# A change to a kernel

A Trainium2 kernel in raw Bass. Each change is traced through the code before it is run; then its result is given, and at the end why.

## The inputs

From the reference program:

~~~python
D_MODEL = 1024
BATCH = 1
SEQ = 256
DEPTH = 2
CHUNK = 64
GDN_HEADS = 8
GDN_DK = 128
GDN_DV = 128
GDN_CONV = 4
GDN_QK = GDN_HEADS * GDN_DK
GDN_V = GDN_HEADS * GDN_DV
GDN_IN = 2 * GDN_QK + 2 * GDN_V + 2 * GDN_HEADS
GDN_DT_MIN = 1e-3
GDN_DT_MAX = 1e-1
S5_GROUP = 16
S5_GROUPS = D_MODEL // S5_GROUP
S5_STATE = 64
S5_DT_MIN = 1e-3
S5_DT_MAX = 1e-1
D_FF = 11 * D_MODEL // 4
N_EXPERTS = 8
TOP_K = 2
D_FF_EXPERT = D_FF // 2
N_EVEN = (DEPTH + 1) // 2
N_ODD = DEPTH // 2
ALPHA = (2 * DEPTH) ** 0.25
BETA_INIT = (8 * DEPTH) ** -0.25
LN_EPS = 1e-5
NORM_EPS = 1e-6
DEPTH_2 = 1
PLE_DIM = 256
CONV_WIDTH = D_MODEL // 2
CONV_HEADS = 8
CONV_K = 3
SGU_WIDTH = D_MODEL // 2
SGU_HEADS = 8
SGU_HEAD_DIM = SGU_WIDTH // SGU_HEADS
CHUNK_2 = 128
MIX_WIDTH = CONV_WIDTH + SGU_WIDTH
IN_PROJ_WIDTH = 3 * CONV_WIDTH + 2 * SGU_WIDTH
N_GROUPS = 4
EXPERTS_PER_GROUP = 8
TOP_K_INNER = 2
D_EXPERT = D_MODEL // 2
EPS = 1e-6
_drawn_inputs = setup_inputs
def setup_inputs(seed=0):
    out = dict(first_inputs(seed))
    for name, value in second_inputs(seed + 1).items():
        if name != "x":
            out[name + "_2"] = value
    return out
def setup_inputs(seed=0):
    import zlib
    import numpy as np
    out = dict(_drawn_inputs(seed))
    spreads = {}
    factors = {'gdn_norm_g': 2.873,
     's5_lam_re': 8.0,
     's5_b_re': 3.083,
     's5_c_re': 3.142,
     'moe_b_router': 8.0,
     'g_sgu_2': 3.185,
     'b_group_2': 6.615,
     'b_router_2': 3.582,
     'g_ple_2': 7.891}
    for name, (base, spread) in spreads.items():
        noise = np.random.default_rng([zlib.crc32(name.encode()), seed]).standard_normal(out[name].shape)
        drawn = base * np.exp(spread * noise) if base else spread * noise
        out[name] = jnp.asarray(drawn.astype(out[name].dtype))
    for name, factor in factors.items():
        out[name] = (out[name] * factor).astype(out[name].dtype)
    return out
~~~

## The kernel

This version passes the check below. Parts that the changes do not touch are left out, as marked.

~~~python
from contextlib import ExitStack
from typing import NamedTuple
import numpy as np
import concourse.bass as bass
from concourse import mybir
F32 = mybir.dt.float32
F32R = mybir.dt.float32r
I32 = mybir.dt.int32
U32 = mybir.dt.uint32
ALU = mybir.AluOpType
ACT = mybir.ActivationFunctionType
AX = mybir.AxisListType
P = 128
SEQ, D = 256, 1024
HALVES, DC = SEQ // P, D // P
# ... lines 16 to 21 left out
PAIRS = S5_GROUPS // 2
STEP = 2
NSTEP = SEQ // STEP
FF_E = 1408
FF_BLOCKS = (4, 4, 3)
EXPERTS, SLOTS1 = 8, 128
# ... lines 28 to 34 left out
UNIT = 4096
RING = 3
NEG = -1e30
# ... lines 38 to 45 left out
        self.sem, self.n = sem, 0
# ... lines 47 to 50 left out
def program(nc, I, out, upto="all"):
    ctx = ExitStack()
    with ctx:
# ... lines 54 to 56 left out
        def sem(name):
            if name not in sems:
                sems[name] = ctx.enter_context(nc.semaphore(name))
            return sems[name]
        xres = sb("xres", [P, HALVES, D])
        consts = sb("consts", [P, 2, P])
        ident, iota = consts[:, 0, :], consts[:, 1, :]
        front = sb("front", [P, UNIT])
        early = front[:, UNIT - 16 * P:].rearrange("p (i c) -> p i c", i=16)
# ... lines 66 to 71 left out
        psum = ctx.enter_context(nc.psum_tensor("psum", [P, 8, 512], F32))
        bank = [psum[:, i, :] for i in range(8)]
# ... lines 74 to 107 left out
        s5_d = cs(DC)
        ln_cols = cs(2, DC)
        w_ln = cs(2, DC, EXPERTS)
        sums_ln = cs(2, EXPERTS)
        idx_u = sb("idx_u", [P, HALVES, 8], U32)
        w_r1, b_r1 = cs(DC, EXPERTS), cs(EXPERTS)
# ... lines 114 to 117 left out
        with nc.sbuf_tensor("sb_ring", [P, RING, UNIT], F32) as ring, \
                nc.sbuf_tensor("sb_xT", [P, DC, SEQ], F32) as xT, \
                nc.sbuf_tensor("sb_lnp", [P, 2, D], F32) as lnp, \
                nc.sbuf_tensor("sb_work", [P, WORK], F32) as work:
            pass
        ring_r = sb("ring_r", [P, RING, UNIT], F32R)
        xT_r = sb("xT_r", [P, DC, SEQ], F32R)
        lnp_r = sb("lnp_r", [P, 2, D], F32R)
        with nc.sbuf_tensor("sb_below_k0", [P, K0_AT], F32), \
                nc.sbuf_tensor("sb_k0_r", [P, D], F32R) as k0_r, \
                nc.sbuf_tensor("sb_below_ffn", [P, FFN_R_AT - K0_AT - D], F32), \
                nc.sbuf_tensor("sb_ffn_r", [P, 3 * D + 2 * SEQ], F32R) as ffn_r:
            pass
        with nc.sbuf_tensor("sb_below_gx", [P, GX_AT], F32), \
                nc.sbuf_tensor("sb_gx_r", [P, 4 * D], F32R) as gx_r, \
                nc.sbuf_tensor("sb_below_gw", [P, GW_AT - GX_AT - 4 * D], F32), \
                nc.sbuf_tensor("sb_gw_r", [P, 3, D], F32R) as gw_r:
# ... lines 135 to 162 left out
        with nc.sbuf_tensor("sb_spare", [P, UNIT], F32) as spare:
            pass
        s5_in_high = sb("s5_in_high", [P, 4, D], F32R)
        def bc(ap, axis, n):
            a = ap.unsqueeze(axis)
            shape = list(a.shape)
            shape[axis] = n
            return a.to_broadcast(shape)
# ... lines 171 to 187 left out
        def mm(o, lhsT, rhs, start=True, stop=True, **kw):
            return nc.tensor.matmul(o, lhsT, rhs, start=start, stop=stop, **kw)
# ... lines 190 to 214 left out
        def dn_high(act, p):
# ... lines 216 to 221 left out
            act.activation(dn_buffer(p), dn_piece(ring, p), ACT.Copy).then_inc(sem("dense_high"), 1)
# ... lines 223 to 225 left out
             .then_inc(sem("dense_low"), 1)
        def dn_columns_tensor(pe, p, o, xh, xlo):
            pe.wait_ge(sem("dense_low"), p + 1)
# ... lines 229 to 235 left out
            pe.wait_ge(sem("dense_low"), p + 1)
# ... lines 237 to 338 left out
        S = cw(HEADS, P)
# ... lines 340 to 373 left out
        def gd_high(act, s):
# ... lines 375 to 387 left out
            act.activation(gd_buffer(s), gd_piece(ring, s), ACT.Copy).then_inc(sem("gdn_high"), 1)
# ... lines 389 to 599 left out
        def gdn_scalar(act):
            act.dma_start(conv_w, I["conv_w"]).then_inc(sem("first_loaded"), 16)
            act.wait_ge(sem("first_loaded"), 32)
            act.activation(gxh[:, :, :], xT[:, :, :], ACT.Copy).then_inc(sem("gdn_high"), 1)
# ... lines 604 to 621 left out
            act.activation(a_log, a_log, ACT.Exp).then_inc(sem("gates_act"), 1)
# ... lines 623 to 633 left out
            act.activation(eg[:, :, :], gc[:, :, :], ACT.Exp).then_inc(sem("gates_act"), 1)
            act.activation(kd_s[:, :, :], kd_s[:, :, :], ACT.Exp).then_inc(sem("gates_act"), 1)
            act.activation(s_scale[:, :, :], bank[0][:, 64:96].rearrange("p (n h) -> p n h", n=2 * HALVES),
                           ACT.Exp).then_inc(sem("gates_act"), 1)
# ... lines 638 to 651 left out
            for G in range(NGRP):
                act.wait_ge(sem("decay_arg"), HD * (G + 1))
                act.activation(grp(DTo, G), grp(DTo, G), ACT.Exp).then_inc(sem("decay_done"), 1)
            for g in range(6 * NGRP):
# ... lines 656 to 658 left out
                act.activation(grp(Wo, g % NGRP), bank_own(g % 2), ACT.Copy).then_inc(sem("w_evac"), 1)
            for G in range(NGRP):
                act.wait_ge(sem("wt_ps"), G + 1)
                act.activation(grp(wT, G).rearrange("p i (c t) -> p c i t", c=2), wt_ps(G), ACT.Copy).then_inc(sem("wt_done"), 1)
# ... lines 663 to 682 left out
        def gdn_vector(v):
# ... lines 684 to 734 left out
            v.tensor_copy(gBo[:, :, :], bc(g_t.rearrange("p a b -> p (a b)"), 2, CHUNK)).then_inc(sem("gates_vector"), 1)
            v.tensor_copy(kbBo[:, :, :], bc(kb_s.rearrange("p a b -> p (a b)"), 2, CHUNK)).then_inc(sem("gates_vector"), 1)
# ... lines 737 to 743 left out
            def masked(m, G):
# ... lines 745 to 748 left out
                v.tensor_tensor(grp(A_levels[m % 2], G), grp(LTo, G), bc(lvl[m], 1, HD), ALU.mult).then_inc(sem("a_done"), 1)
# ... lines 750 to 773 left out
            for m in range(6):
                for G in range(NGRP):
                    g = NGRP * m + G
                    idb = bc(ident_own, 1, HD)
# ... lines 778 to 813 left out
            for n in range(2 * HALVES):
# ... lines 815 to 823 left out
                for b in range(2):
# ... lines 825 to 827 left out
                    else:
                        v.wait_ge(sem("qs_ps"), 2 * (n - 1) + b + 1)
                        v.tensor_tensor(o_rows[rows, j, :], bank3(2 + b)[rows], bc(eg[rows, h, HD * b:HD * b + HD], 2, P),
# ... lines 831 to 855 left out
            def x_low(h):
                for q in range(2):
                    o = (slice(None), slice(4 * q, 4 * q + 4), slice(h * P, (h + 1) * P))
                    v.wait_ge(sem("xT_ready"), 2 * h + q + 1)
                    v.tensor_tensor(xl[o], bank3(2 * h + q), xT_r[o].bitcast(F32), ALU.subtract).then_inc(sem("xl_ready"), 1)
# ... lines 861 to 870 left out
        def gdn_gpsimd(g):
            g.wait_ge(sem("z_done"), 4)
            g.wait_ge(sem("small_loaded"), 16 * NLOADS)
            for h in range(HALVES):
                z_h = zs[:, h, :].rearrange("p (e d) -> p e d", e=HEADS)
                g.tensor_tensor(z_h, z_h, bc(norm_g, 1, HEADS), ALU.mult).then_inc(sem("zg_done"), 1)
# ... lines 877 to 881 left out
        y0re = fw(PAIRS, 32)
        y0im = fw(PAIRS, 32)
        y1re = fw(PAIRS, 32)
        y1im = fw(PAIRS, 32)
        k0 = fw(DC, P)
        s5_phase_at = fw.at
        cosT = fw(PAIRS, NSTEP)
        sinT = fw(PAIRS, NSTEP)
        uT = fw(DC, SEQ)
        s5_hid = fw(DC, SEQ)
        rot_r, rot_i, pw_r, pw_i, decay2 = (fw(PAIRS) for _ in range(5))
        s5_tmp_at = fw.at
        NP2 = DC * S5_STATE + PAIRS
        fp = Carver(work, s5_tmp_at, WORK)
        lam_re, lam_im, dt, lr, th, rho, kk_, sn, ar, ai, t0 = (fp(NP2) for _ in range(11))
        t1 = spare[:, 3 * D:3 * D + NP2]
        fp(512)
        bbar_r, bbar_i = fp(PAIRS, 32), fp(PAIRS, 32)
        cc_ = Carver(work, s5_phase_at, s5_phase_at + 2 * PAIRS * NSTEP)
        b1_re, b1_im, m1 = cc_(PAIRS, 32), cc_(PAIRS, 32), cc_(PAIRS, 32)
        b2_re, b2_im, br_, bi_, m2, abr, abi = (cc_(DC, S5_STATE) for _ in range(7))
        assert K0_AT == DC * 4 * P + 4 * PAIRS * 32 and FFN_R_AT == K0_AT + D + 2 * PAIRS * NSTEP
# ... lines 904 to 907 left out
        ff_silu = [s5_hid[:, 6 + i, :] for i in range(2)]
        FF_ORDER = []
# ... lines 910 to 913 left out
        FF_PIECES = len(FF_ORDER)
# ... lines 915 to 921 left out
        PI_LO = float(np.nextafter(np.float32(np.pi), np.float32(0)))
# ... lines 923 to 933 left out
        FF_LAST = FF_PIECES - 2
# ... lines 935 to 939 left out
        def ffn_tensor(pe):
            for s, (kind, b, c) in enumerate(FF_ORDER[:FF_LAST]):
# ... lines 942 to 955 left out
                else:
# ... lines 957 to 959 left out
                    for k in range(DC):
                        mm(o, wh_[:, k, :], xT_r[:, k, :], k == 0, False)
                        mm(o, wl_[:, k, :], xT_r[:, k, :], False, False)
                        ins = mm(o, wh_[:, k, :], xl[:, k, :], False, k == DC - 1)
                ins.then_inc(sem("ffn_used"), 1)
            for h in range(HALVES):
                t = slice(h * P, (h + 1) * P)
                for s in range(FF_LAST, FF_PIECES):
                    f = NCH - FF_PIECES + s
# ... lines 969 to 978 left out
                ins.then_inc(sem("ffn_used"), 1)
        def ffn_scalar(act):
            for s in range(FF_PIECES + 5):
                if s < FF_PIECES:
                    unit_ready(act, ff_unit(s))
                    if s >= 3:
                        act.wait_ge(sem("ffn_used"), s - 2)
                    act.activation(ff_buffer(s), ff_piece(ring, s), ACT.Copy).then_inc(sem("ffn_high"), 1)
                if 0 <= s - 3 < FF_PIECES and FF_ORDER[s - 3][0] == "g":
                    kind, b, c = FF_ORDER[s - 3]
                    f = ff_chunk(b, c)
                    act.wait_ge(sem("ffn_used"), s - 1)
# ... lines 991 to 993 left out
                if 0 <= s - 4 < FF_PIECES and FF_ORDER[s - 4][0] == "g":
                    kind, b, c = FF_ORDER[s - 4]
                    f = ff_chunk(b, c)
                    act.wait_ge(sem("ffn_mul"), f + 1)
                    if f >= 3:
                        act.wait_ge(sem("ffn_used"), FF_ORDER.index(("d",) + ff_bc(f - 3)) + 1)
# ... lines 1000 to 1011 stand in the diff
            for p in range(3):
                dn_high(act, D_S5IN + p)
            norm_scalar(act, 1)
            turn_evacuate(act, 1, None, xT_r)
# ... lines 1016 to 1021 left out
        def ffn_vector(v):
            for s in range(FF_PIECES + 5):
                if 0 <= s - 4 < FF_PIECES and FF_ORDER[s - 4][0] == "g":
# ... lines 1025 to 1028 left out
                if s < FF_PIECES:
# ... lines 1030 to 1032 left out
                if 0 <= s - 4 < FF_PIECES and FF_ORDER[s - 4][0] == "g":
# ... lines 1034 to 1040 left out
            for h in range(HALVES):
                v.wait_ge(sem("ffn_used"), FF_LAST + h + 1)
# ... lines 1043 to 1047 left out
            for h in range(HALVES):
                for q in range(2):
                    o = (slice(None), slice(4 * q, 4 * q + 4), slice(h * P, (h + 1) * P))
                    v.wait_ge(sem("xT_ready"), 4 + 2 * h + q + 1)
                    v.tensor_tensor(s5_x_low[o], bank3(2 * h + q), xT_r[o].bitcast(F32), ALU.subtract)\
                     .then_inc(sem("xl_ready"), 1)
            dn_low(v, D_S5IN + 2)
            for s in range(FF_PIECES + 5, FF_PIECES + 8):
# ... lines 1056 to 1060 left out
        def s5_prepare(v, s):
# ... lines 1062 to 1064 left out
                return t[:, l2].rearrange("p (q s) -> p q s", q=DC)
            def st1(t):
                return bc(t[:, st], 2, 32)
            def masked(j, t, g2):
# ... lines 1069 to 1076 stand in the diff
                dve_link(v, v.tensor_scalar(kk_, kk_, MAGIC, None, ALU.subtract))
                dve_link(v, v.scalar_tensor_tensor(th, kk_, -C1, th, ALU.mult, ALU.add))
# ... lines 1079 to 1085 stand in the diff
                dve_link(v, v.tensor_tensor(kk_, kk_, t1, ALU.add))
            if s == 8:
                dve_link(v, v.reciprocal(kk_, kk_))
# ... lines 1089 to 1095 stand in the diff
                dve_link(v, v.tensor_tensor(t1[:, st], t0[:, st], t0[:, st], ALU.mult))
                dve_link(v, v.tensor_tensor(rot_r, sn[:, st], sn[:, st], ALU.mult))
                dve_link(v, v.tensor_tensor(rot_r, t1[:, st], rot_r, ALU.subtract))
                dve_link(v, v.tensor_tensor(t1[:, st], t0[:, st], sn[:, st], ALU.mult))
                dve_link(v, v.tensor_scalar(rot_i, t1[:, st], 2.0, None, ALU.mult))
            if s == 13:
                v.tensor_tensor(ar, rho, t0, ALU.mult)
                v.tensor_tensor(ai, rho, sn, ALU.mult)
                dve_link(v, v.tensor_tensor(decay2, rho[:, st], rho[:, st], ALU.mult))
            if s == 14:
                dve_link(v, v.tensor_scalar(t0, ar, 1.0, None, ALU.subtract))
                v.tensor_tensor(rho, t0, lam_re, ALU.mult)
                dve_link(v, v.tensor_tensor(t1, ai, lam_im, ALU.mult))
            if s == 15:
                dve_link(v, v.tensor_tensor(rho, rho, t1, ALU.add))
                v.tensor_tensor(sn, ai, lam_re, ALU.mult)
# ... lines 1112 to 1160 left out
            def square():
                sq_t = t0[:, 0:PAIRS]
# ... lines 1163 to 1167 left out
            def turn(m, lo, hi, part, first=0, n=PAIRS):
                i, a, o = slice(first, first + n), slice(lo, hi), slice(m + lo, m + hi)
                tmp = work[:, s5_tmp_at:s5_tmp_at + n * (hi - lo)].rearrange("p (a m) -> p a m", a=n)
                p_r, p_i = bc(pw_r[:, i], 2, hi - lo), bc(pw_i[:, i], 2, hi - lo)
# ... lines 1172 to 1190 left out
            if s == 49:
                square()
            for i in range(8):
                if s == (50, 52, 54, 56, 58, FF_PIECES + 5, FF_PIECES + 6, FF_PIECES + 7)[i]:
# ... lines 1195 to 1207 stand in the diff
            for q in range(DC):
                o = bank[6 + q // 4][:, (q % 4) * P:(q % 4 + 1) * P]
                def flat(t):
                    return t[:, PQ * q:PQ * (q + 1), :].rearrange("p a b -> p (a b)")
                mm(o, flat(bbar_r), flat(y0re), True, False)
                ins = mm(o, flat(bbar_i), flat(y0im), False, True)
                if q % 4 == 3:
                    ins.then_inc(sem("k0_ps"), 1)
        def s5_tensor(pe):
            def projected(c):
                if c >= 2:
                    pe.wait_ge(sem("s5_u_done"), c - 1)
                dn_columns_tensor(pe, D_S5IN + c, bank[c % 2][:, 0:SEQ], xT_r, s5_x_low)
            def driven(q):
# ... lines 1222 to 1224 left out
                for ri in range(2):
                    for s in range(STEP):
                        for i in range(PQ):
                            r = slice(32 * i, 32 * i + 32)
                            ins = mm(s5_in()[:, i, ri, :],
                                     bt[r, q, 2 * s + ri, :], uT[r, q, s::STEP], s == 0, s == STEP - 1)
                ins.then_inc(sem("s5_in_ps"), 1)
# ... lines 1232 to 1241 stand in the diff
                    for i in range(PQ):
                        mm(yb[32 * i:32 * i + 32, :, 1], y0[:, PQ * z + i, :], hh[:, i, :], False, False, skip_group_check=True)
                    for i in range(PQ):
                        ins = mm(yb[32 * i:32 * i + 32, 1:, 0], y1[:, PQ * z + i, :], hh[:, i, 0:NSTEP - 1], False, True,
                                 skip_group_check=True)
                ins.then_inc(sem("s5_y_ps"), 1)
# ... lines 1248 to 1256 left out
            pe.wait_ge(sem("ln_scaled"), 1)
            for m in range(2):
                for k in range(DC):
                    mm(bank[0][:, EXPERTS * m:EXPERTS * (m + 1)], ones, w_ln[:, m, k, :], k == 0, k == DC - 1)
            for z in range(DC - 3, DC):
                read_out(z)
            def turned(h, q):
                pe.wait_ge(sem("glu_summed"), 2 * q + h + 1)
                for c in range(4):
                    ins = pe.transpose(bank[2 * q + h][:, c * P:(c + 1) * P],
                                       xres[:, h, 512 * q + c * P:512 * q + (c + 1) * P], ident)
                ins.then_inc(sem("turned"), 1)
            def logits(h, q):
                pe.wait_ge(sem("xT_ready"), 4 * TSTAGE[2] + 2 * q + h + 1)
                for k in range(4 * q, 4 * q + 4):
                    ins = mm(bank[h][:, 0:EXPERTS], sums_T[:, k, h * P:(h + 1) * P], w_ln[:, 0, k, :], k == 0, k == DC - 1)
                if q == 1:
                    ins.then_inc(sem("logits_ps"), 1)
            def last_rows(h):
                t = slice(h * P, (h + 1) * P)
                for i in range(1, 4):
                    p = D_GLU + 12 + i
                    if h == 0:
                        pe.wait_ge(sem("dense_low"), p + 1)
                    wh_, wl_ = dn_buffer(p), dn_piece(ring_r, p)
                    for k in range(2):
                        kk = 2 * i + k
                        mm(bank[6 + h][:, :], xT_r[:, kk, t], wh_[:, k, :], False, False)
# ... lines 1285 to 1291 stand in the diff
                    dn_rows_tensor(pe, D_GLU + 4 * j + i, (bank[2 * j][:, :], bank[2 * j + 1][:, :]), xT_r, hid_low)
            last_rows(0)
            turned(0, 0)
            turned(1, 0)
# ... lines 1296 to 1299 left out
            logits(0, 1)
            turned(1, 1)
            logits(1, 1)
            awake(6, 4)
# ... lines 1304 to 1310 stand in the diff
                act.activation(uT[:, c, :], bank[c % 2][:, 0:SEQ], ACT.Copy).then_inc(sem("s5_u_done"), 1)
            for q in range(DC):
                if q == DC - 1:
# ... lines 1314 to 1322 stand in the diff
                act.wait_ge(sem("dense_used"), D_GLU + (8, 14 + 2 * h)[j])
                if j > 0:
                    act.wait_ge(sem("glu_done"), h + 1)
                act.activation(glu_s[:, h, :], bank[4 * j + 2 + h][:, :], ACT.Sigmoid).then_inc(sem("glu_sig"), 1)
            def evacuated(h, q):
                act.wait_ge(sem("turned"), 4 * TSTAGE[2] + 2 * q + h + 1)
                act.activation(sums_T[:, 4 * q:4 * q + 4, h * P:(h + 1) * P], bank3(2 * q + h), ACT.Copy).then_inc(sem("xT_ready"), 1)
# ... lines 1330 to 1338 left out
            evacuated(1, 0)
            gate(1, 1)
            evacuated(0, 1)
            norm_root(act, 2, 0)
# ... lines 1343 to 1348 stand in the diff
                v_re, v_im = s5_in()[:, :, 0, :], s5_in()[:, :, 1, :]
                cq, sq_ = cosT[:, PQ * q:PQ * (q + 1), :], sinT[:, PQ * q:PQ * (q + 1), :]
                v.wait_ge(sem("s5_in_ps"), q + 1)
                if q >= 2:
                    v.wait_ge(sem("s5_post"), q - 1)
                v.tensor_tensor(B[:, 0], v_re, cq, ALU.mult)
                v.tensor_tensor(B[:, 1], v_im, sq_, ALU.mult)
                v.tensor_tensor(B[:, 2], v_im, cq, ALU.mult)
                v.tensor_tensor(B[:, 3], v_re, sq_, ALU.mult).then_inc(sem("s5_pre"), 1)
            def summed(z):
                B = rotb[z % 2]
                v.wait_ge(sem("s5_pre"), z + 1)
                v.tensor_tensor(B[:, 0], B[:, 0], B[:, 1], ALU.add)
                v.tensor_tensor(B[:, 2], B[:, 2], B[:, 3], ALU.subtract).then_inc(sem("s5_turned"), 1)
# ... lines 1363 to 1373 stand in the diff
                v.wait_ge(sem("s5_scan"), z + 1)
                if z >= 2:
                    v.wait_ge(sem("s5_y_ps"), z - 1)
                v.tensor_tensor(B[:, 4], B[:, 1], cq, ALU.mult)
                v.scalar_tensor_tensor(B[:, 5], B[:, 3], -1.0, sq_, ALU.mult, ALU.mult)
                v.tensor_tensor(B[:, 6], B[:, 1], sq_, ALU.mult)
                v.tensor_tensor(B[:, 7], B[:, 3], cq, ALU.mult).then_inc(sem("s5_post"), 1)
            dn_low(v, D_S5IN + 3)
            v.wait_ge(sem("router_loaded"), 80)
            for m in range(2):
                ins = v.tensor_tensor(w_ln[:, m, :, :], w_r1, bc(ln_cols[:, m, :], 2, EXPERTS), ALU.mult)
            ins.then_inc(sem("ln_scaled"), 1)
            for q in range(DC + 1):
                if q < DC:
                    turned_in(q)
                for c in (2 * q + 4, 2 * q + 5):
                    if c < DC:
# ... lines 1391 to 1398 stand in the diff
                    scanned(q - 1)
                if q == 2:
                    for i in range(2):
                        v.wait_ge(sem("k0_ps"), i + 1)
                        v.tensor_tensor(k0[:, 4 * i:4 * i + 4, :], bank[6 + i][:, :].rearrange("p (q c) -> p q c", q=4),
# ... lines 1404 to 1415 stand in the diff
            for p in range(D_GLU + 2, D_GLU + 11):
                dn_low(v, p)
            def summed(j, h):
                v.wait_ge(sem("glu_sig"), 2 * j + h + 1)
# ... lines 1420 to 1449 left out
                f = slice(512 * q, 512 * q + 512)
                v.scalar_tensor_tensor(xres[:, h, f], centred[:, h, f], rstd[:, h, :], lnp[:, 1, f], ALU.mult, ALU.add)\
                 .then_inc(sem("rows_normed"), 1)
        def hid_split(v, z):
# ... lines 1454 to 1465 stand in the diff
        sel = ew(HALVES, P)
        selg = ew(HALVES, P)
        selT = ew(SEQ)
        e_silu = [ew(512) for _ in range(2)]
# ... lines 1470 to 1485 left out
        mask1, comb1 = ew(HALVES, EXPERTS), ew(HALVES, EXPERTS)
        rank1 = ew(EXPERTS + 1, HALVES)
        gate1 = ew(EXPERTS + 1, HALVES)
# ... lines 1489 to 1505 left out
        def pick_vector(v, src):
            top_vector(v, src)
            shape = [P, 2, HALVES, 8]
            dve_link(v, v.tensor_tensor(oh[:, :, :, :], iota[:, 0:8].unsqueeze(1).unsqueeze(1).to_broadcast(shape),
                                        topi[:, :, 0:2].rearrange("p h i -> p i h").unsqueeze(3).to_broadcast(shape), ALU.is_equal))
# ... lines 1511 to 1518 left out
        def top2_scalar(act, n):
            act.wait_ge(sem("top_diff"), n + 1)
            act.activation(gw[:, :, 1:2], gw[:, :, 0:1], ACT.Exp).then_inc(sem("top_exp"), 1)
# ... lines 1522 to 1538 left out
        LAST_EXPERT = EXPERTS - 1
        def m1_pe_names(e):
# ... lines 1541 to 1543 left out
            if e == EXPERTS:
# ... lines 1545 to 1549 left out
        def m1_act_names(e):
# ... lines 1551 to 1553 left out
            if e == EXPERTS:
# ... lines 1555 to 1557 left out
        def m1_dve_names(e):
# ... lines 1559 to 1561 left out
            if e == EXPERTS:
# ... lines 1563 to 1566 left out
        def m1_counts(names_of):
            table, n = {}, 0
            for e in range(-1, EXPERTS + 1):
# ... lines 1570 to 1585 left out
        def split_high(act, e, i):
# ... lines 1587 to 1591 left out
            act.activation(wh[half_home(e, i)][:, 0:half_size(i)], half_raw(e, i), ACT.Copy).then_inc(sem("m1_high"), 1)
# ... lines 1593 to 1599 left out
        def moe1_tensor(pe):
            rank_tensor(pe, 0, mask1, EXPERTS)
# ... lines 1602 to 1610 left out
            def combine(last=False):
                for i in (0, 2, 1, 3) if last else range(4):
                    if last:
                        pe.wait_ge(dved, M1_DVE[EXPERTS, f"ol{i % 2}"])
# ... lines 1615 to 1636 left out
            def turn(e, b, o):
                pe.wait_ge(dved, M1_DVE[e, f"h{b}"])
                for c in range(FF_BLOCKS[b]):
                    ins = pe.transpose(o[:, c * P:(c + 1) * P], e_hid[:, c * P:(c + 1) * P], ident)
# ... lines 1641 to 1665 left out
            for e in range(EXPERTS):
# ... lines 1667 to 1689 left out
                if even:
                    for o in range(2):
                        for h in range(HALVES):
                            ins = pe.transpose(bank[6][:, SEQ * o + P * h:SEQ * o + P * (h + 1)],
                                               sel_pair[:, h, P * o:P * (o + 1)].bitcast(F32), ident)
# ... lines 1695 to 1721 left out
        def moe1_scalar(act):
# ... lines 1723 to 1751 left out
            for h in range(HALVES):
                act.wait_ge(sem("rows_normed"), rows_at(2) + 2 * h + 2)
                act.activation(x1_high[:, h, :], xres[:, h, :], ACT.Copy).then_inc(sem("rows_high"), 1)
# ... lines 1755 to 1759 left out
            for e in range(EXPERTS):
# ... lines 1761 to 1774 left out
                if even:
                    act.wait_ge(ped, M1_PE[e, "st"])
                    act.activation(selT_pair[:, :, :], bank[6][:, :].rearrange("p (o t) -> p o t", o=2), ACT.Copy).then_inc(step, 1)
                high(e, 16, 17)
                if even:
                    act.wait_ge(ped, M1_PE[e, "gs"])
                    act.activation(gate_slot, bank[2][:, 0:2], ACT.Copy).then_inc(step, 1)
# ... lines 1782 to 1801 left out
        def moe1_vector(v):
# ... lines 1803 to 1859 left out
            def turned(e, b):
                n = FF_BLOCKS[b]
                v.wait_ge(actd, M1_ACT[e, f"th{b}"])
                v.tensor_tensor(htl[:, b % 2, 0:n, :], bank3(6 if b == 0 else 7)[:, 0:n, :],
                                hth[:, b % 2, 0:n, :].bitcast(F32), ALU.subtract).then_inc(step, 1)
            def weighted():
# ... lines 1866 to 1869 left out
                v.tensor_copy(gate1[:, 0:EXPERTS, :].rearrange("p e h -> p h e"), comb1[:, :, :]).then_inc(sem("mask_ready"), 1)
# ... lines 1871 to 1915 left out
            v.wait_ge(step, M1_DVE[EXPERTS, "c3"])
# ... lines 1917 to 2095 left out
        def moe2_scalar(act):
            act.wait_ge(sem("logits_ps"), 2 * HALVES)
            for h in range(HALVES):
                act.wait_ge(sem("rstd_ready"), 2 * 5 + h + 1)
                act.activation(x6_high[:, h, :], xres[:, h, :], ACT.Copy, scale=rstd[:, h, :]).then_inc(sem("rows_high"), 1)
            act.wait_ge(sem("group_max"), 1)
            for h in range(HALVES):
                act.activation(gexp[:, h, :], lg[:, h, 0:GROUPS2], ACT.Exp, bias=gw[:, h, 4:5]).then_inc(sem("group_exp"), 1)
# ... lines 2104 to 2128 left out
            for g in range(PACKS):
# ... lines 2130 to 2136 left out
                if even:
                    act.wait_ge(ped, M2_PE[g, "st"])
                    act.activation(selT_packs[:, :, :], bank[3][:, :].rearrange("p (o t) -> p o t", o=2), ACT.Copy).then_inc(step, 1)
                    act.wait_ge(ped, M2_PE[g, "gs"])
                    act.activation(gate_slot, bank[6][:, 0:2], ACT.Copy).then_inc(step, 1)
# ... lines 2142 to 2145 left out
        def moe2_vector(v):
# ... lines 2147 to 2168 left out
            v.tensor_tensor(mask2[:, :, :].rearrange("p h (g e) -> p h g e", g=GROUPS2),
                            topi[:, :, :].unsqueeze(2).to_broadcast(by_group), in_group, ALU.mult).then_inc(sem("mask_ready"), 1)
# ... lines 2171 to 2180 left out
            def selected(pair):
                for h in range(HALVES):
                    o = sel_pair[:, h, :].rearrange("p (o e s) -> p o e s", o=2, e=PACK)
                    shape = [P, 2, PACK, SLOTS2]
                    v.tensor_tensor(o, iota[:, 0:SLOTS2].unsqueeze(1).unsqueeze(1).to_broadcast(shape),
                                    rank2[:, 2 * pair:2 * pair + 2, h, :].unsqueeze(3).to_broadcast(shape), ALU.is_equal).then_inc(step, 1)
# ... lines 2187 to 2308 left out
        def overflow_scalar(act, n):
            nb = len(OVER_BLOCKS[n])
            step = sem(f"over_step{n}")
            with act.If(over_flag(act, n) == 1):
                with act.Fori(0, OVER_EXPERTS[n]) as it:
# ... lines 2314 to 2320 left out
                    act.activation(selT, bank[3][:, 0:SEQ], ACT.Copy).then_inc(step, 1)
# ... lines 2322 to 2382 left out
        def x2_round(act, n):
            t = TSTAGE[n]
            for h in range(HALVES):
                for q in range(2):
                    o = (slice(None), slice(4 * q, 4 * q + 4), slice(h * P, (h + 1) * P))
                    act.wait_ge(sem("xT_ready"), 4 * t + 2 * h + q + 1)
                    act.activation(xT_r[o], x2_whole[o], ACT.Copy).then_inc(sem("x_rounded"), 1)
        def x2_split(v, n, *halves):
            m = 0 if n == 4 else 1
            for h in halves or range(HALVES):
                for q in range(2):
                    o = (slice(None), slice(4 * q, 4 * q + 4), slice(h * P, (h + 1) * P))
                    v.wait_ge(sem("x_rounded"), 10 * m + 2 * h + q + 1)
                    v.tensor_tensor(x2_low[o], x2_whole[o], xT_r[o].bitcast(F32), ALU.subtract).then_inc(sem("x_split"), 1)
# ... lines 2397 to 2445 left out
                        pe.wait_ge(sem("dense_low"), D_WOUT2 + p + 1)
# ... lines 2447 to 2481 left out
        def mix2_scalar(act):
            mix2_loads(act)
            for c in range(NC2):
# ... lines 2485 to 2488 left out
                act.activation(cT[:, c, :], bank[c // 2][:, SEQ * (c % 2):SEQ * (c % 2) + SEQ], ACT.Copy).then_inc(sem("c_done"), 1)
            for p in range(D_WIN2 + 7, D_WIN2 + 17):
                dn_high(act, p)
            for c in range(NC2):
                act.wait_ge(sem("conv2_done"), c + 1)
                act.activation(y2_high[:, c, :], ycT[:, c, :], ACT.Copy).then_inc(sem("x_rounded"), 1)
# ... lines 2495 to 2509 left out
            for h in range(HALVES):
                act.wait_ge(sem("ys_ps"), h + 1)
                act.activation(y2_high[:, NC2:, h * P:(h + 1) * P], bank3(h), ACT.Copy).then_inc(sem("x_rounded"), 1)
# ... lines 2513 to 2515 left out
        def mix2_vector(v):
# ... lines 2517 to 2519 left out
            for h in range(HALVES):
                v.wait_ge(sem("rstd_ready"), 2 * 4 + h + 1)
                v.tensor_scalar(r_diag[:, h, :], ident, rstd[:, h, :], None, ALU.mult).then_inc(sem("mix2_operand"), 1)
            v.memset(zT[:, :, 0:CONV2_TAPS - 1], 0.0)
            v.wait_ge(sem("mix2_loaded"), 32)
            v.tensor_tensor(wsT[:, :, :], wsT[:, :, :], bc(upto_t, 1, SGU_HEADS), ALU.mult).then_inc(sem("mix2_operand"), 1)
# ... lines 2526 to 2587 left out
            def evacuated(h, q):
                v.wait_ge(sem("turned"), 4 * TSTAGE[5] + 2 * q + h + 1)
                v.tensor_tensor(xT[:, 4 * q:4 * q + 4, h * P:(h + 1) * P], bank3(4 + 2 * q + h),
                                bc(g_cols[:, 1, 4 * q:4 * q + 4], 2, P), ALU.mult).then_inc(sem("xT_ready"), 1)
# ... lines 2592 to 2611 left out
        def emb_scalar(act, j, h):
            act.wait_ge(sem("side_ps"), 1 + 2 * j + h + 1)
            act.activation(emb[:, h, 512 * j:512 * j + 512], bank[4 + h][:, :], ACT.Copy).then_inc(sem("side_kept"), 1)
# ... lines 2615 to 2625 left out
        def sums_evacuate(v):
            for m, i in enumerate(QUARTERS):
                v.wait_ge(sem("turned"), 4 * TSTAGE[6] + m + 1)
                v.tensor_tensor(quarter(ple_whole, i), combine_bank(i).rearrange("p (c t) -> p c t", c=4),
                                bc(g_cols[:, 2, 4 * (i % 2):4 * (i % 2) + 4], 2, P), ALU.mult).then_inc(sem("xT_ready"), 1)
        def sums_round(act):
            for m, i in enumerate(QUARTERS):
                act.wait_ge(sem("xT_ready"), 4 * TSTAGE[6] + m + 1)
                act.activation(quarter(xT_r, i), quarter(ple_whole, i), ACT.Copy).then_inc(sem("x_rounded"), 1)
# ... lines 2635 to 2657 left out
            v.wait_ge(sem("dense_low"), D_PLE + 2)
# ... lines 2659 to 2674 left out
        LAST = {"gdn": 1, "ffn": 2, "s5": 3, "moe1": 4, "mix2": 5, "moe2": 6, "all": 7}[upto]
# ... lines 2676 to 2678 left out
        def _(sp):
# ... lines 2680 to 2684 left out
            def released(u):
# ... lines 2686 to 2693 left out
                elif u < U_S5IN:
                    last = max(s for s in range(FF_PIECES) if ff_unit(s) == u)
                    sp.wait_ge(sem("ffn_used"), last + 1 if last < FF_LAST else FF_PIECES)
# ... lines 2697 to 2715 left out
            for name, dst in (("w_ba", w_ba), ("a_log", a_log), ("dt_bias", dt_bias),
                              ("norm_g", norm_g), ("consts", consts[:, :, :]), ("early", early[:, :, :]), ("x_rows", xres[:, :, :]),
                              ("g_cols", g_cols), ("conv2_w", conv2_w), ("b_sp", b_sp), ("s5_d", s5_d)):
                sp.dma_start(dst, I[name]).then_inc(sem("small_loaded"), 16)
            load_norm(sp, 0)
            for name, dst in (("w_r1", w_r1), ("b_r1", b_r1), ("w_r2", w_r2), ("b_r2", b_r2), ("ln_cols", ln_cols)):
# ... lines 2722 to 2727 left out
            if LAST >= 2:
                for u in range(U_FFN, U_S5IN):
                    e, i = divmod(u - U_FFN, 9)
                    if u == U_FFN + RING:
                        sp.wait_ge(sem("phase_done"), phase(1))
                        for name, dst in (("lam_re", lam_re), ("lam_im", lam_im), ("log_dt", dt), ("c_re", y0re), ("c_im", y0im),
# ... lines 2734 to 2740 left out
            if LAST >= 3:
# ... lines 2742 to 2748 left out
                for i in (1, 0):
                    sp.wait_ge(sem("ffn_used"), FF_PIECES - 2 - 2 * i)
                    sp.dma_start(lnp[:, i, :], I["ln_rows"][1, i]).then_inc(sem("lnp_loaded"), 16)
                dense_phase(U_GLU, 4)
            if LAST >= 4:
# ... lines 2754 to 2762 left out
                for e in range(EXPERTS):
# ... lines 2764 to 2773 left out
            if LAST >= 5:
# ... lines 2775 to 2779 left out
            if LAST >= 6:
# ... lines 2781 to 2799 left out
            if LAST >= 7:
# ... lines 2801 to 2804 left out
            nst = {1: 0, 2: 1, 3: 2, 4: 4, 5: 5, 6: 6, 7: 7}[LAST]
            src = xn if LAST == 7 else xres
# ... lines 2807 to 2811 left out
        def _(pe):
# ... lines 2813 to 2815 left out
            if LAST >= 2:
# ... lines 2817 to 2820 left out
            if LAST >= 3:
                s5_tensor(pe)
            if LAST >= 4:
# ... lines 2824 to 2831 left out
            if LAST >= 5:
                mix2_tensor(pe)
            if LAST >= 6:
                moe2_tensor(pe)
                sums_tensor(pe)
            if LAST >= 7:
                ple_tensor(pe)
        @block.scalar
        def _(act):
            gdn_scalar(act)
            phase_end(act, 1)
            if LAST >= 2:
                ffn_scalar(act)
            if LAST >= 3:
                s5_scalar(act)
            if LAST >= 4:
# ... lines 2848 to 2854 left out
            if LAST >= 5:
                mix2_scalar(act)
            if LAST >= 6:
# ... lines 2858 to 2863 left out
            if LAST >= 7:
                ple_scalar(act)
        @block.vector
        def _(v):
            gdn_vector(v)
            phase_end(v, 1)
            if LAST >= 2:
                ffn_vector(v)
            if LAST >= 3:
                s5_vector(v)
            if LAST >= 4:
# ... lines 2875 to 2883 left out
            if LAST >= 5:
                mix2_vector(v)
            if LAST >= 6:
                overflow_vector(v, 1, moe2_vector(v))
                sums_evacuate(v)
                sums_split(v)
            if LAST >= 7:
                ple_vector(v)
        @block.gpsimd
# ... lines 2893 to 2898 stand in the diff
                x2_split(g, 4, 0)
                phase_end(g, 4)
            if LAST >= 6:
                for p in range(D_PLE, D_PLE + 2):
# ... lines 2903 to 2908 left out
    I = {name: nc.dram_tensor(name, a.shape, F32, kind="ExternalInput").ap() for name, a in arrays.items()}
# ... lines 2910 to 2913 left out
def constants():
# ... lines 2915 to 2926 left out
    early = [same & (k <= m), np.concatenate([own(np.where(k <= m, 0.0, NEG)), own(k == m)], axis=1), same,
             (k < CHUNK) & (m >= 0), (k >= CHUNK) & (m >= 0), k < m, (k >= 0) & (m >= 0), k <= m,
             k // 32 == m // 32, half] + levels[4:] + levels[:4]
    return [np.ascontiguousarray(np.stack([np.asarray(a, np.float32) for a in t], axis=1))
            for t in ([k == m, m + 0 * k], early)]
def layouts(inp):
# ... lines 2933 to 2949 left out
    A["consts"], A["early"] = constants()
# ... lines 2951 to 2954 left out
    A["s5_d"] = chunkcols(inp["s5_d"][0])
    A["ln_rows"] = np.stack([np.stack([rep(inp[n][i, j]) for n in ("ln_g", "ln_b")]) for i in range(2) for j in range(2)])
    chan = 8 * np.arange(DC)[None, :] + (np.arange(P) // 32 * 2 + np.arange(P) // 16 % 2)[:, None]
    pair = 2 * np.arange(PAIRS)[None, :] + (np.arange(P) // S5_STATE)[:, None]
# ... lines 2959 to 2961 left out
    A["lam_re"], A["lam_im"] = both(inp["s5_lam_re"][0]), both(inp["s5_lam_im"][0])
    A["log_dt"] = both(np.repeat(inp["s5_log_dt"][0][:, None], S5_STATE, axis=1))
    def paired(t):
        o = np.zeros((2, S5_STATE, PAIRS, 2, S5_CH), f32)
        t = t.reshape(PAIRS, 2, S5_STATE, S5_CH)
        for g in range(2):
            o[g, :, :, g, :] = t[:, g].transpose(1, 0, 2)
        return o.reshape(P, PAIRS, 32)
# ... lines 2970 to 2974 left out
    A["w_r1"], A["b_r1"] = kchunks(inp["moe_w_router"][0]), rep(inp["moe_b_router"][0])
# ... lines 2976 to 3006 left out
    exps = [blocks(inp["moe_w1"][0, e], inp["moe_w3"][0, e], inp["moe_w2"][0, e]) for e in range(EXPERTS)]
# ... lines 3008 to 3015 left out
~~~

## The check

Each version is built for the chip and then run in the instruction-level simulator with its race detector on. The run must end, and the outputs must be finite and agree with the reference within bounds. A version can fail by a data race, a semaphore race, a deadlock, NaN or inf, wrong values, a read of memory that it has not written, or a refusal by the build. The simulator fills memory that was never written with NaN and refuses most reads of bytes that still belong to an earlier tile.

## Change 1, to the kernel above

~~~diff
--- before.py
+++ after.py
@@ -1000,12 +1000,12 @@
                     act.activation(ff_hh[:, f % 3, :], ff_silu[f % 2], ACT.Copy).then_inc(sem("ffn_hh"), 1)
                 if s == 3:
                     act.wait_ge(sem("s5_loaded"), 16 * LOADS_S5)
-                    act.activation(dt, dt, ACT.Exp).then_inc(sem("s5_dt"), 1)
+                    act.activation(dt, dt, ACT.Exp).then_inc(sem("s5_polar"), 1)
                 if s == 6:
-                    act.wait_ge(sem("s5_lr"), 1)
+                    act.wait_ge(sem("s5_args"), 1)
                     act.activation(rho, lr, ACT.Exp).then_inc(sem("s5_polar"), 1)
                 if s == 8:
-                    act.wait_ge(sem("s5_theta"), 1)
+                    act.wait_ge(sem("s5_args"), 2)
                     act.activation(sn, th, ACT.Sin).then_inc(sem("s5_polar"), 1)
                     act.activation(t0, th, ACT.Sin, scale=0.5).then_inc(sem("s5_polar"), 1)
             assert FF_PIECES % 3 == 0
@@ -1069,8 +1069,8 @@
                 return v.tensor_scalar(bt[:, :, j, S5_STATE * g2:S5_STATE * (g2 + 1)], t[:, :, :], half_mask[:, g2:g2 + 1],
                                        None, ALU.mult)
             if s == 4:
-                v.wait_ge(sem("s5_dt"), 1)
-                v.tensor_tensor(lr, lam_re, dt, ALU.mult).then_inc(sem("s5_lr"), 1)
+                v.wait_ge(sem("s5_polar"), 1)
+                v.tensor_tensor(lr, lam_re, dt, ALU.mult).then_inc(sem("s5_args"), 1)
                 dve_link(v, v.tensor_tensor(th, lam_im, dt, ALU.mult))
             if s == 5:
                 dve_link(v, v.tensor_scalar(kk_, th, 1.0 / TWO_PI, MAGIC, ALU.mult, ALU.add))
@@ -1079,7 +1079,7 @@
             if s == 6:
                 dve_link(v, v.scalar_tensor_tensor(th, kk_, -C2, th, ALU.mult, ALU.add))
                 dve_link(v, v.scalar_tensor_tensor(th, kk_, -C3, th, ALU.mult, ALU.add))
-                v.tensor_scalar(th, th, PI_LO, -PI_LO, ALU.min, ALU.max).then_inc(sem("s5_theta"), 1)
+                v.tensor_scalar(th, th, PI_LO, -PI_LO, ALU.min, ALU.max).then_inc(sem("s5_args"), 1)
             if s == 7:
                 dve_link(v, v.tensor_tensor(kk_, lam_re, lam_re, ALU.mult))
                 dve_link(v, v.tensor_tensor(t1, lam_im, lam_im, ALU.mult))
@@ -1089,7 +1089,7 @@
             if s == 10:
                 v.tensor_scalar(y0im[:, :, :], y0im[:, :, :], -1.0, None, ALU.mult)
             if s == 11:
-                v.wait_ge(sem("s5_polar"), 3)
+                v.wait_ge(sem("s5_polar"), 4)
                 dve_link(v, v.tensor_tensor(t0, t0, t0, ALU.mult))
                 dve_link(v, v.tensor_scalar(t0, t0, -2.0, 1.0, ALU.mult, ALU.add))
             if s == 12:
@@ -1195,13 +1195,14 @@
                     turn(64, 32 * (i // 2 % 2), 32 * (i // 2 % 2) + 32, i % 2, PAIRS // 2 * (i // 4), PAIRS // 2)
         ft = Carver(work, s5_tmp_at, WORK)
         rotb = [ft(8, PAIRS // DC, NSTEP) for _ in range(2)]
-        s5_y = [spare[:, 3 * D + SEQ * i:3 * D + SEQ * (i + 1)] for i in range(2)]
+        d_diag = spare[:, 3 * D:4 * D].rearrange("p (z c) -> p z c", z=DC)
+        PQ = PAIRS // DC
+        dec_rows = [early[:, i:i + PQ, :] for i in (0, 10)]
         GLU_AT = 26112
         glu_s = work[:, GLU_AT:GLU_AT + D].rearrange("p (h n) -> p h n", h=HALVES)
         glu_t = work[:, GLU_AT + D:GLU_AT + D + 512]
         sums_T = work[:, SPLIT_AT:SPLIT_AT + DC * SEQ].rearrange("p (k t) -> p k t", k=DC)
         centred = work[:, XN_AT:XN_AT + 2 * D].rearrange("p (h d) -> p h d", h=HALVES)
-        PQ = PAIRS // DC
         def s5_in():
             return psum[:, 2:2 + PQ, 0:2 * NSTEP].rearrange("p i (r t) -> p i r t", r=2)
         def own_step(pe):
@@ -1232,10 +1233,12 @@
             def read_out(z):
                 if z == 0:
                     pe.wait_ge(sem("k0_done"), 2)
+                    pe.wait_ge(sem("s5_pool"), 3)
                 if z >= 2:
-                    pe.wait_ge(sem("s5_y_done"), z - 1)
+                    pe.wait_ge(sem("s5_gelu"), 2 * (z - 1))
                 yb = bank[6 + z % 2][:, 0:SEQ].rearrange("p (n s) -> p n s", s=STEP)
-                mm(yb[:, :, 0], k0[:, z, :], uT[:, z, 0::STEP], True, False, skip_group_check=True)
+                mm(bank[6 + z % 2][:, 0:SEQ], d_diag[:, z, :], uT[:, z, :], True, False, skip_group_check=True)
+                mm(yb[:, :, 0], k0[:, z, :], uT[:, z, 0::STEP], False, False, skip_group_check=True)
                 pe.wait_ge(sem("s5_post"), z + 1)
                 for part, (y0, y1) in enumerate(((y0re, y1re), (y0re, y1re), (y0im, y1im), (y0im, y1im))):
                     hh = rotb[z % 2][:, 4 + part, :, :]
@@ -1285,7 +1288,8 @@
                         mm(bank[6 + h][:, :], hid_low[:, kk, t], wh_[:, k, :], False, False)
                         ins = mm(bank[6 + h][:, :], xT_r[:, kk, t], wl_[:, k, :], False, kk == DC - 1)
                 ins.then_inc(sem("dense_used"), 1 + h)
-            pe.wait_ge(sem("s5_y_done"), DC)
+            pe.wait_ge(sem("s5_gelu"), 2 * DC)
+            pe.wait_ge(sem("ln_scaled"), 2)
             for j in range(4):
                 for i in range(4 if j < 3 else 1):
                     pe.wait_ge(sem("hid_split"), 2 * i + 2)
@@ -1304,7 +1308,14 @@
         def s5_scalar(act):
             act.wait_ge(sem("xl_ready"), 8)
             load_norm(act, 2)
+            def decay_row(z):
+                if z >= 2:
+                    act.wait_ge(sem("s5_scan"), z - 1)
+                act.activation(dec_rows[z % 2][:, :, 1:], bc(decay2[:, PQ * z:PQ * (z + 1)], 2, NSTEP - 1), ACT.Copy)\
+                   .then_inc(sem("dec_ready"), 1)
             for c in range(DC):
+                if c in (1, 2):
+                    decay_row(c - 1)
                 if c + 3 < DC:
                     dn_high(act, D_S5IN + c + 3)
                 act.wait_ge(sem("dense_used"), D_S5IN + c + 1)
@@ -1314,9 +1325,12 @@
                     act.wait_ge(sem("s5_in_ps"), DC)
                     for i in range(3):
                         dn_high(act, D_GLU + i)
-                act.wait_ge(sem("s5_y_done"), q + 1)
-                act.activation(xT_r[:, q, :], s5_y[q % 2], ACT.Gelu).then_inc(sem("s5_gelu"), 1)
-                act.activation(s5_hid[:, q, :], s5_y[q % 2], ACT.Gelu).then_inc(sem("s5_gelu"), 1)
+                act.wait_ge(sem("s5_y_ps"), q + 1)
+                if q + 2 < DC:
+                    decay_row(q + 2)
+                y = bank[6 + q % 2][:, 0:SEQ]
+                act.activation(xT_r[:, q, :], y, ACT.Gelu).then_inc(sem("s5_gelu"), 1)
+                act.activation(s5_hid[:, q, :], y, ACT.Gelu).then_inc(sem("s5_gelu"), 1)
             for p in range(D_GLU + 3, D_GLU + 8):
                 dn_high(act, p)
             def gate(j, h):
@@ -1343,6 +1357,13 @@
             evacuated(1, 1)
             norm_root(act, 2, 1)
             split_high(act, 0, 1)
+        def s5_gpsimd(g):
+            for t in dec_rows:
+                g.memset(t[:, :, 0:1], 0.0).then_inc(sem("s5_pool"), 1)
+            g.wait_ge(sem("ffn_used"), FF_PIECES)
+            for z in range(DC):
+                ins = g.tensor_scalar(d_diag[:, z, :], ident, s5_d[:, z:z + 1], None, ALU.mult)
+            ins.then_inc(sem("s5_pool"), 1)
         def s5_vector(v):
             def turned_in(q):
                 B = rotb[q % 2]
@@ -1363,11 +1384,13 @@
             def scanned(z):
                 B = rotb[z % 2]
                 v.wait_ge(sem("s5_turned"), z + 1)
-                for i in range(PQ):
-                    dec = decay2[:, PQ * z + i:PQ * z + i + 1].to_broadcast([P, NSTEP])
-                    v.tensor_tensor_scan(B[:, 1, i, :], dec, B[:, 0, i, :], 0.0, ALU.mult, ALU.add)
-                    ins = v.tensor_tensor_scan(B[:, 3, i, :], dec, B[:, 2, i, :], 0.0, ALU.mult, ALU.add)
-                ins.then_inc(sem("s5_scan"), 1)
+                v.wait_ge(sem("s5_pool"), 2)
+                v.wait_ge(sem("dec_ready"), z + 1)
+                def flat(t):
+                    return t.rearrange("p i t -> p (i t)")
+                v.tensor_tensor_scan(flat(B[:, 1]), flat(dec_rows[z % 2]), flat(B[:, 0]), 0.0, ALU.mult, ALU.add)
+                v.tensor_tensor_scan(flat(B[:, 3]), flat(dec_rows[z % 2]), flat(B[:, 2]), 0.0, ALU.mult, ALU.add)\
+                 .then_inc(sem("s5_scan"), 1)
             def turned_out(z):
                 B = rotb[z % 2]
                 cq, sq_ = cosT[:, PQ * z:PQ * (z + 1), :], sinT[:, PQ * z:PQ * (z + 1), :]
@@ -1391,8 +1414,6 @@
                         dn_low(v, D_S5IN + c)
                 if q >= 1:
                     summed(q - 1)
-                if q >= 3:
-                    s5_out(v, q - 3)
                 if q >= 4:
                     hid_split(v, q - 4)
                 if q >= 1:
@@ -1404,12 +1425,10 @@
                                         bc(blk32, 1, 4), ALU.mult).then_inc(sem("k0_done"), 1)
                 if q >= 1:
                     turned_out(q - 1)
-            s5_out(v, DC - 2)
             hid_split(v, DC - 3)
             dn_low(v, D_GLU)
             v.tensor_scalar(sums_ln[:, 0, :], bank[0][:, 0:EXPERTS], -1.0, None, ALU.mult)
-            v.tensor_tensor(sums_ln[:, 1, :], bank[0][:, EXPERTS:2 * EXPERTS], b_r1, ALU.add)
-            s5_out(v, DC - 1)
+            v.tensor_tensor(sums_ln[:, 1, :], bank[0][:, EXPERTS:2 * EXPERTS], b_r1, ALU.add).then_inc(sem("ln_scaled"), 1)
             hid_split(v, DC - 2)
             dn_low(v, D_GLU + 1)
             hid_split(v, DC - 1)
@@ -1454,12 +1473,6 @@
             v.wait_ge(sem("s5_gelu"), 2 * z + 2)
             v.tensor_tensor(hid_low[:, z, :], s5_hid[:, z, :], xT_r[:, z, :].bitcast(F32), ALU.subtract)\
              .then_inc(sem("hid_split"), 1)
-        def s5_out(v, z):
-            v.wait_ge(sem("s5_y_ps"), z + 1)
-            if z >= 2:
-                v.wait_ge(sem("s5_gelu"), 2 * (z - 1))
-            v.scalar_tensor_tensor(s5_y[z % 2], uT[:, z, :], s5_d[:, z:z + 1], bank[6 + z % 2][:, 0:SEQ], ALU.mult, ALU.add)\
-             .then_inc(sem("s5_y_done"), 1)
         ew = Carver(work, 0, WORK)
         xeT = ew(DC, P)
         assert ew.at == SEL_AT
@@ -2893,6 +2906,8 @@
         def _(g):
             gdn_gpsimd(g)
             phase_end(g, 1)
+            if LAST >= 3:
+                s5_gpsimd(g)
             if LAST >= 4:
                 for p in range(D_WIN2, D_WIN2 + 3):
                     dn_low(g, p)
~~~

### Trace

1. The diff, in order.
   - `s5_dt`, `s5_lr` and `s5_theta` fold into `s5_polar` (Scalar to Vector, final wait 3 becomes 4) and `s5_args` (Vector to Scalar).
   - `s5_y` goes. `d_diag` takes `spare` columns 3072..4095, and `dec_rows` takes `early` entries 0..3 and 10..13. `PQ` = 4 moves up.
   - `read_out` waits `s5_pool` 3 and `s5_gelu`, and begins with a `d_diag` matmul over 256 columns of bank 6/7.
   - The PE wait before GLU becomes `s5_gelu` 16 and `ln_scaled` 2.
   - Scalar gains `decay_row`, and its Gelus read PSUM.
   - `s5_gpsimd` is new: two memsets and eight diagonals.
   - `scanned` becomes two scans of 512 elements.
   - The `s5_out` calls go, `ln_scaled` gains an increment, and gpsimd calls `s5_gpsimd` after `phase_end(g, 1)`.

2. Merged semaphores. `s5_polar` gets dt=1, rho=2, sn=3, t0=4, all from Scalar. Vector waits 1 at s=4. rho cannot fire before Vector's `lr` raises `s5_args` to 1, so value 1 means dt alone. `s5_args` gets lr=1 and th=2, and Scalar waits 1, then 2. At s=11 the wait for 4 includes both sines. No cycle: dt, lr, rho, th, sn.

3. `early` entries. From `constants()`: 0 to 4 are the same-chunk and half-chunk masks, 5 is `k < m`, 6 ones, 7 `k <= m`, 8 the 32-blocks, 9 `half`, 10..15 the levels. The rows cover 0..3 and 10..13. The masks S5 and later phases visibly use (`ones`, `blk32`, `half_mask`, the triangles) fit entries 5 to 9 and stay outside. P = NSTEP = 128, so each row set is a contiguous [128, 4, 128].

4. Scan values. `flat` gives 512 elements. At t = 0, 128, 256, 384 the factor is the memset 0, so the state becomes the input alone, as with initial 0.0. Columns 1..127 hold decay2 of that pair. All bytes are written: column 0 by gpsimd (`s5_pool` 2), the rest by Scalar (`dec_ready` z+1). `decay2` is written by Vector at s=13, before the `xl_ready` 8 that Scalar waits for.

5. Reuse of decay rows. Rows 0 and 1 are filled at c=1 and c=2. For z=2, Scalar waits `s5_scan` 1, so scan 0 has left row 0. For z=7 it waits 6, so scan 5 has left row 1. `dec_ready` reaches 8.

6. Does `decay_row` close a cycle? Row z follows `s5_y_ps` z-1, the read-out of z-2, which needs `s5_post` z-1, given by Vector at q=z-1. Vector wants row z at q=z+1. For z=2: read-out 0 needs k0_done (q=2) and post 1 (q=1), both before scan 2 at q=3. For z=7: read-out 5 needs post 6 (q=6) and Gelu 3, against scan 7 at q=8. At q=8 `hid_split(4)` needs Gelu 4, hence post 5. The PE loop of read-outs 0 to 4 is left out, but the last three come after it and none needs a later scan than it needed before.

7. PSUM of the read-out. The first matmul has start=True over columns 0..255, and the k0 product now has start=False. The Trainium skill's PSUM page says a start clears the bank's written bits and writes its own columns, after which later products add. Even columns get D·u + k0·u plus state terms; odd columns get D·u plus state terms. A diagonal stationary matrix gives s5_d[channel] times u, matching the removed formula. Operands are F32 like `k0` and `uT`.

8. Bank 6/7 turns. Read-out z≥2 waits `s5_gelu` 2(z-1): z=2 waits 2, z=7 waits 12, both Gelus of z-2. Read-outs 0 and 1 follow k0_done 2, after Vector's last k0 read. Gelu q waits `s5_y_ps` q+1 and uses the other bank from the read-out in flight. Later users of banks 6/7 wait `s5_gelu` 16.

9. Removed `s5_out` waits. Vector reads the sums in bank 0, formerly behind `s5_y_ps` 7. Now `hid_split(DC - 3)` waits `s5_gelu` 12, which implies `s5_y_ps` 6, the read-out of z=5, issued after the bank 0 matmuls. Covered. GLU's overwrite of bank 0 used to wait for `s5_y_done` 8; `ln_scaled` 2 replaces it, on the instruction that reads last. The first `ln_scaled` value is 1 and the PE waits for it earlier.

10. `d_diag` against `spare`. `s5_in_high` is [P, 4, D] over what looks like the same bytes, so row 3 would coincide with `d_diag`. Do the S5 input pieces use row 3? `dn_buffer` is left out. The printed lines rotate FFN buffers by three (`if s >= 3`, `ffn_used` s - 2), assert `FF_PIECES % 3 == 0` just before the S5 input highs, and prefetch three. `t1` and the old `s5_y` both begin exactly at 3*D. That reads as three slots in rows 0..2 for the S5 input pieces, with none of them in row 3. The new region extends past the old 544 columns but stays in row 3.

11. `t1` lies under `d_diag`. gpsimd waits `ffn_used` FF_PIECES. The last FFN pieces need Vector's low splits at steps after s=15 and the other early preparation that visibly uses `t1`, so those accesses are over. `ident` and `s5_d` were loaded, and gpsimd waited `small_loaded` in the first phase. The PE waits `s5_pool` 3. Later GLU highs beginning with piece 3 follow the last Gelu, so no read of `d_diag` remains. GpSimd touches SBUF only; a tensor_scalar with a [P,1] scalar is legal there.

12. The memsets. They come directly after `phase_end(g, 1)` with no wait of their own, on column 0 of masks that GDN's Vector and PE work reads. gpsimd's printed GDN work is short, so the order rests on `phase_end` or the left-out lines 877 to 881. Their text is not printed. The later diagonals have an explicit wait, while these rely on the phase boundary. If `phase_end` only increments, this is a race; the printed lines do not show that. This stays the chief open risk.

13. Gelu writes. `xT_r[:, q]` was guarded through `s5_y_done`; `s5_y_ps` is its source and still follows PE's earlier projections in program order. `hid_split` keeps its `s5_gelu` wait.

14. Weighing. Counts, banks, scan values and rotations close. The riskiest new access is the memset of `early` at the phase boundary, closed only if `phase_end(g, 1)` holds gpsimd; second is row 3 of `spare`, closed against the S5 input pieces by the modulo-three rotation. The forecast is a pass, with a data race as the alternative.

Verdict before the run: it passes the check (chance of passing: 71 in 100).

### Result

The version passed the check. It also gave the right result on a Trainium2 chip.

## Why change 1 passed

A near version failed with a data race:

~~~text
PsumBankConflict: PSUM bank conflict (core 0): PE WRITE(psum) and the earlier DVE READ(psum) both use PSUM bank 0, partitions 0-31, and nothing orders them: the earlier instruction is DVE instruction #773 and engine PE is only synchronized with DVE instructions through #771.
Prior Instruction I-13643 : DVE TensorTensor out=[dt.float32@sb_front_set+836:[[4096, 128], [1, 8]]] in=[dt.float32@psum_set+8:[[4096, 128], [1, 8]], dt.float32@sb_front_set+908:[[4096, 128], [1, 8]]] op=AluOpType.add 
[cut]
~~~

From that version to this one:

~~~diff
--- before.py
+++ after.py
@@ -1290,4 +1290,5 @@
                 ins.then_inc(sem("dense_used"), 1 + h)
             pe.wait_ge(sem("s5_gelu"), 2 * DC)
+            pe.wait_ge(sem("ln_scaled"), 2)
             for j in range(4):
                 for i in range(4 if j < 3 else 1):
@@ -1428,5 +1429,5 @@
             dn_low(v, D_GLU)
             v.tensor_scalar(sums_ln[:, 0, :], bank[0][:, 0:EXPERTS], -1.0, None, ALU.mult)
-            v.tensor_tensor(sums_ln[:, 1, :], bank[0][:, EXPERTS:2 * EXPERTS], b_r1, ALU.add)
+            v.tensor_tensor(sums_ln[:, 1, :], bank[0][:, EXPERTS:2 * EXPERTS], b_r1, ALU.add).then_inc(sem("ln_scaled"), 1)
             hid_split(v, DC - 2)
             dn_low(v, D_GLU + 1)
~~~

The easiest place to break is bank 0 between the layer-norm sums and the GLU products. Vector reads it last in `v.tensor_tensor(sums_ln[:, 1, :], bank[0][:, EXPERTS:2 * EXPERTS], b_r1, ALU.add)`, and PE then overwrites it in the `for j in range(4)` loop. Before the change `s5_out(v, DC - 1)` stood after that read and raised `s5_y_done`, and PE waited for `DC`. The new `s5_gelu` wait is for Scalar's Gelus, and nothing they wait for depends on Vector's read, so it says nothing of that read.

The near version had only that wait between `last_rows` and the loop. Its message names a DVE TensorTensor add reading `psum_set+8`, 8 columns wide, which is `bank[0][:, EXPERTS:2 * EXPERTS]`. It was instruction #773, while PE was synchronized with DVE only through #771. #771 is likely in `dn_low(v, D_GLU)`, two instructions earlier. This version puts `.then_inc(sem("ln_scaled"), 1)` on that add and `pe.wait_ge(sem("ln_scaled"), 2)` before the loop. The first increment comes from the `w_ln` products, so 2 means the add is done.

The rule is the message's: accesses of two engines to one PSUM bank and partitions need an order. The Trainium skill's page on PSUM says the same per bank and 32-partition quadrant.

The trace in hindsight. The forecast was right. Step 9 decided it: `ln_scaled` 2 replaces what `s5_y_done` 8 gave, "on the instruction that reads last", and the near run shows the hazard is real. Its other count also holds: `hid_split(DC - 3)` waits for 12, hence `s5_y_ps` 6, after the bank 0 sums.



Step 10 guessed at `dn_buffer`, which is left out. Step 12 left the order of the memsets on `early` open, since `phase_end` is not printed; steps 6 and 11 rest partly on left-out loops. The simulator pass with its race detector settles that these make no reported race or deadlock in this version. The chip run shows a right result, but does not show which unseen line gives each order.

To carry over. When a change removes the instruction whose increment also covered an earlier PSUM read on the same engine, check that the next writer of that bank still waits on that reading engine at or after the read; a wait on another engine's progress orders it only if that progress itself depends on the read.
